# A change to a kernel

A Trainium2 kernel in Tile. Each change is traced through the code before it is run; then its result is given, and at the end why.

## The inputs

From the reference program:

~~~python
D_MODEL = 1024
BATCH = 1
SEQ = 2048
DEPTH = 1
DEC_BATCH = 1
DEC_SEQ = 32
PAST_LEN = 256
CHUNK = 64
D_MIX = D_MODEL
D_CONV = D_MIX // 2
CONV_W = 3
N_HEADS = 4
HEAD_DIM = (D_MIX - D_CONV) // N_HEADS // 2
V_DIM = 2 * HEAD_DIM
QK_W = N_HEADS * 2 * HEAD_DIM
V_W = N_HEADS * V_DIM
IN_COLS = 3 * D_CONV + 2 * QK_W + V_W
SPLITS = (D_CONV, 2 * D_CONV, 3 * D_CONV, 3 * D_CONV + QK_W, 3 * D_CONV + 2 * QK_W)
D_FF = 4 * D_MODEL
PLE_DIM = 256
Q_BLOCK = 128
NEG_INF = -1e30
RMS_EPS = 1e-6
kernel_name = "hymba_conv_diffattn_streaming_step"
_drawn_inputs = setup_inputs
def setup_inputs(seed: int = 0) -> dict:
    key = jax.random.key(seed)
    ks = jax.random.split(key, 25)
    f = jnp.float32
    def nrm(k, shape, scale):
        return jax.random.normal(k, shape, f) * scale
    def gain(k, shape):
        return 1.0 + 0.05 * jax.random.normal(k, shape, f)
    return {
        "x_prompt": nrm(ks[0], (BATCH, SEQ, D_MODEL), 1.0),
        "x_sample": nrm(ks[1], (DEC_BATCH, DEC_SEQ, D_MODEL), 1.0),
        "cache_k": nrm(ks[2], (DEPTH, DEC_BATCH, PAST_LEN, N_HEADS, 2 * HEAD_DIM), 1.0),
        "cache_v": nrm(ks[3], (DEPTH, DEC_BATCH, PAST_LEN, N_HEADS, V_DIM), 1.0),
        "state_conv": nrm(ks[4], (DEPTH, DEC_BATCH, CONV_W - 1, D_CONV), 1.0),
        "p_prompt": nrm(ks[5], (DEPTH, BATCH, SEQ, PLE_DIM), 1.0),
        "p_sample": nrm(ks[6], (DEPTH, DEC_BATCH, DEC_SEQ, PLE_DIM), 1.0),
        "w_in": nrm(ks[7], (DEPTH, D_MODEL, IN_COLS), D_MODEL ** -0.5),
        "w_conv": nrm(ks[8], (DEPTH, CONV_W, D_CONV), CONV_W ** -0.5),
        "b_conv": nrm(ks[9], (DEPTH, D_CONV), 0.02),
        "lambda_q1": nrm(ks[10], (DEPTH, HEAD_DIM), 0.1),
        "lambda_k1": nrm(ks[11], (DEPTH, HEAD_DIM), 0.1),
        "lambda_q2": nrm(ks[12], (DEPTH, HEAD_DIM), 0.1),
        "lambda_k2": nrm(ks[13], (DEPTH, HEAD_DIM), 0.1),
        "g_subln": gain(ks[14], (DEPTH, V_DIM)),
        "w_out": nrm(ks[15], (DEPTH, D_MIX, D_MODEL), D_MIX ** -0.5),
        "g_pre_mix": gain(ks[16], (DEPTH, D_MODEL)),
        "g_post_mix": gain(ks[17], (DEPTH, D_MODEL)),
        "g_pre_mlp": gain(ks[18], (DEPTH, D_MODEL)),
        "g_post_mlp": gain(ks[19], (DEPTH, D_MODEL)),
        "w_up": nrm(ks[20], (DEPTH, D_MODEL, D_FF), D_MODEL ** -0.5),
        "w_down": nrm(ks[21], (DEPTH, D_FF, D_MODEL), D_FF ** -0.5),
        "w_pe": nrm(ks[22], (DEPTH, PLE_DIM, D_MODEL), PLE_DIM ** -0.5),
        "w_pe_gate": nrm(ks[23], (DEPTH, D_MODEL, D_MODEL), D_MODEL ** -0.5),
        "g_pe": gain(ks[24], (DEPTH, D_MODEL)),
    }
def setup_inputs(seed=0):
    import zlib
    import numpy as np
    out = dict(_drawn_inputs(seed))
    spreads = {}
    factors = {'b_conv': 5.308, 'lambda_q1': 200.0, 'lambda_q2': 48.424, 'lambda_k2': 8.0}
    for name, (base, spread) in spreads.items():
        noise = np.random.default_rng([zlib.crc32(name.encode()), seed]).standard_normal(out[name].shape)
        drawn = base * np.exp(spread * noise) if base else spread * noise
        out[name] = __import__('jax').numpy.asarray(drawn.astype(out[name].dtype))
    for name, factor in factors.items():
        out[name] = (out[name] * factor).astype(out[name].dtype)
    return out
~~~

## The kernel

This version passes the check below. Parts that the changes do not touch are left out, as marked.

~~~python
from contextlib import ExitStack
import concourse.bass as bass
import concourse.tile as tile
from concourse import mybir
from concourse.masks import make_identity
from concourse._compat import with_exitstack
F16 = mybir.dt.float16
F32 = mybir.dt.float32
I32 = mybir.dt.int32
AF = mybir.ActivationFunctionType
ALU = mybir.AluOpType
AX = mybir.AxisListType
PSUM = bass.MemoryType.PSUM
DRAM = bass.MemoryType.DRAM
P = 128
D = 1024
FT = D // P
S = 2048
NTG = 4
TG = 512
NH = 4
DS = 32
PAST = 256
NKS = PAST + DS
NFC = 16
EPS = 1e-6
BIG = 3.0e38
EXP_MASK = 0x7F800000
@with_exitstack
def hymba_step_kernel(
    ctx: ExitStack,
    tc: tile.TileContext,
    x_prompt, x_sample, cache_k, cache_v, state_conv, p_prompt, p_sample,
    w_in, w_conv, b_conv, lambda_q1, lambda_k1, lambda_q2, lambda_k2, g_subln,
    w_out, g_pre_mix, g_post_mix, g_pre_mlp, g_post_mlp, w_up, w_down,
    w_pe, w_pe_gate, g_pe,
    y_prompt, y_sample, k_prompt, v_prompt, conv_prompt, k_sample, v_sample, conv_sample,
):
    nc = tc.nc
    V, A, G, T = nc.vector, nc.scalar, nc.gpsimd, nc.tensor
    ld = nc.sync.dma_start
    st = nc.sync.dma_start
    xp = x_prompt[0]
# ... lines 44 to 53 left out
    cst = ctx.enter_context(tc.tile_pool(name="cst", bufs=1))
    dram = ctx.enter_context(tc.tile_pool(name="dram", bufs=1, space=DRAM))
    ptp = ctx.enter_context(tc.tile_pool(name="ptp", bufs=2, space=PSUM))
    pss = ctx.enter_context(tc.tile_pool(name="pss", bufs=1, space=PSUM))
    smb = pss.tile([P, TG], F32, name="smb")
    turn = {"o": 0}
    here = {}
    def small_o():
        k = turn["o"] = turn["o"] + 1
        return smb[:, (k % 4) * P:(k % 4 + 1) * P]
    mixc_d = dram.tile([NH, P, S], F32, name="mixc_d")
    ya_d = dram.tile([NH, 2, P, S], F16, name="ya_d")
    h_d = dram.tile([S, D], F32, name="h_d")
    hs_d = dram.tile([DS, D], F32, name="hs_d")
    def t1(tag, n=1, bufs=None):
        return here["small"].tile([P, n], F32, tag=tag, name=tag, bufs=bufs)
    ident = cst.tile([P, P], F32, name="ident")
    make_identity(nc, ident)
    ones = cst.tile([1, P], F32, name="ones")
    G.memset(ones, 1.0)
    mhalf = cst.tile([P, 1], F32, name="mhalf")
    G.memset(mhalf, -0.5)
    def ts(eng, out, a, s1, op0, s2=None, op1=None):
        if op1 is None:
            eng.tensor_scalar(out=out, in0=a, scalar1=s1, scalar2=None, op0=op0)
        else:
            eng.tensor_scalar(out=out, in0=a, scalar1=s1, scalar2=s2, op0=op0, op1=op1)
    def stt(out, a, s1, b, op0, op1):
        V.scalar_tensor_tensor(out=out, in0=a, scalar=s1, in1=b, op0=op0, op1=op1)
    MUL, ADD, SUB, MAX = ALU.mult, ALU.add, ALU.subtract, ALU.max
    def rstd_of(ss, inv_n, rows=P, eps=EPS, tag="rs"):
        r = t1(tag)
        ts(G, r[:rows], ss[:rows], inv_n, MUL, eps, ADD)
        G.tensor_tensor(out=r[:rows], in0=r[:rows], in1=mhalf[:rows], op=ALU.pow)
        return r
    def cut2(e, x, lo, rows=P):
        if lo is not None:
            ts(V, e[:rows], x[:rows], lo, MAX)
        ts(V, e[:rows].bitcast(I32), e[:rows].bitcast(I32), EXP_MASK, ALU.bitwise_and)
    def inv2(e, k, tag, pool=None, rows=P):
        s = (pool or here["small"]).tile([P, 1], F32, tag="i_" + tag, name="i_" + tag)
        ts(V, s[:rows].bitcast(I32), e[:rows].bitcast(I32), -1.0, MUL, float((254 + k) << 23), ADD)
        return s
    def absmax(x, tag="am"):
        m = t1(tag)
        V.tensor_reduce(out=m[:x.shape[0]], in_=x, op=MAX, axis=AX.XY if len(x.shape) == 3 else AX.X,
                        apply_absolute_value=True)
        return m
    def max_row(m):
        pt = ptp.tile([P, TG], F32, tag="tp", name="pmx")[0:1, :P]
        T.transpose(pt, m, ident)
        mx = t1("p2mx")
        V.tensor_reduce(out=mx[:1], in_=pt, op=MAX, axis=AX.X)
        return mx
    def max_all(mx, tag, lo, pool=None):
        pb = ptp.tile([P, TG], F32, tag="tp", name="pmb")[:, 0:1]
        T.matmul(pb, ones, mx[:1], start=True, stop=True)
        e = (pool or here["small"]).tile([P, 1], F32, tag="e_" + tag, name="e_" + tag)
        cut2(e, pb, lo)
        return e
    def absval(o, x):
        stt(o, x, -1.0, x, MUL, MAX)
    def prod(a, b, tag, c=1.0, pool=None):
        o = (pool or here["small"]).tile([P, 1], F32, tag=tag, name=tag)
        ts(G, o, a, b, MUL, c, MUL)
        return o
    def split(hi, lo, src, scale):
        A.activation(out=hi, in_=src, func=AF.Copy, scale=scale)
        stt(lo, src, scale, hi, MUL, SUB)
    def split_in_place(hi, lo, src, scale):
        ts(G, src, src, scale, MUL, 1.0, MUL)
        A.activation(out=hi, in_=src, func=AF.Copy, scale=1.0)
        G.tensor_tensor(out=lo, in0=src, in1=hi, op=SUB)
    def transpose_tile(src, rows, nf, hi, lo, scale=1.0):
        for f0 in range(0, nf, 4):
            n = min(4, nf - f0)
            pt = ptp.tile([P, TG], F32, tag="tp", name="ptr")
            for i in range(n):
                T.transpose(pt[:, i * rows:(i + 1) * rows], src[:rows, (f0 + i) * P:(f0 + i + 1) * P], ident[:rows, :rows])
            split(hi[:, f0:f0 + n, :], lo[:, f0:f0 + n, :], pt[:, :n * rows].rearrange("p (i c) -> p i c", c=rows), scale)
    def scaled_gain(pool, src, name, k):
        g = pool.tile([P, src.shape[0]], F32, name=name)
        ld(out=g, in_=src.partition_broadcast(P))
        return (g,) + gain_scale(g, name, k)
    def gain_scale(g, name, k):
        e = cst.tile([P, 1], F32, name=name + "_e")
        cut2(e, absmax(g), 2.0 ** -20)
        s = inv2(e, k, name, cst)
        i = cst.tile([P, 1], F32, name=name + "_i")
        ts(V, i, e, 2.0 ** -k, MUL)
        return e, s, i
    s_put = ExitStack()
    s12 = ExitStack()
    def right(name, **kw):
        return s12.enter_context(tc.tile_pool(name=name, side="right", **kw))
    put = s_put.enter_context(tc.tile_pool(name="put", bufs=1))
# ... lines 150 to 155 left out
    plin = ctx.enter_context(tc.tile_pool(name="plin", bufs=2, space=PSUM))
    psc = s12.enter_context(tc.tile_pool(name="psc", bufs=1, space=PSUM))
    uh = put.tile([P, FT, S], F16, name="uh")
    ul = put.tile([P, FT, S], F16, name="ul")
    ush = put.tile([P, FT, DS], F16, name="ush")
    usl = put.tile([P, FT, DS], F16, name="usl")
    mix_s = cst.tile([P, NH, DS], F32, name="mix_s")
    yas_h = cst.tile([P, NH, DS], F16, name="yas_h")
    yas_l = cst.tile([P, NH, DS], F16, name="yas_l")
    mconv = cst.tile([P, NH * (NTG + 1)], F32, name="mconv")
    nlam = cst.tile([P, 1], F32, name="nlam")
    alam = cst.tile([P, 1], F32, name="alam")
    wcv = cst.tile([P, 3, NH], F32, name="wcv")
    bcv = cst.tile([P, NH], F32, name="bcv")
    hist = cst.tile([P, 2, NH], F32, name="hist")
    gsa = cst.tile([P, 1], F32, name="gsa")
    gain = {}
    def lin():
        return plin.tile([P, TG], F32, tag="mm", name="lin")
    def cols(tg):
        return slice(tg * TG, (tg + 1) * TG)
    class Chunk:
        def __init__(self, grp, j):
            self.grp, self.j, self.done, self.pool = grp, j, 0, None
        def step(self):
            self.done += 1
            getattr(self, "s%d" % self.done)()
        def s1(self):
            c0 = self.grp * 512 + self.j * P
            self.sg = ring.tile([P, FT, P], F32, tag="stg", bufs=2, name="stg")
            ld(out=self.sg, in_=win[:, c0:c0 + P].rearrange("(t p) c -> p t c", p=P))
        def s2(self):
            self.m = absmax(self.sg)
        def s3(self):
            self.mx = max_row(self.m)
        def s4(self):
            self.e = max_all(self.mx, "w", 2.0 ** -30)
            self.sw = inv2(self.e, 14, "w")
            self.iw = prod(self.e, gain["isu"], "iw", 2.0 ** -14)
        def s5(self):
            pool = self.pool or ring
            w = self.w = pool.tile([P, 2, FT, P], F16, tag="wq" if self.grp == 3 else "whl",
                                   bufs=1 if self.pool else 2, name="whl")
            split(w[:, 0], w[:, 1], self.sg, self.sw)
    STEPS = 5
    GQ, GK, GV, GC, GX, GB = 3, 4, 5, 1, 2, 0
    order = [Chunk(*c) for c in (
        (GC, 0), (GX, 0), (GQ, 0), (GK, 0), (GV, 0),
        (GB, 0), (GQ, 1), (GK, 1), (GV, 1),
        (GC, 1), (GX, 1), (GB, 1), (GQ, 2), (GK, 2), (GV, 2),
        (GC, 2), (GX, 2), (GB, 2), (GQ, 3), (GK, 3), (GV, 3),
        (GC, 3), (GX, 3), (GB, 3))]
    place = {(c.grp, c.j): k for k, c in enumerate(order)}
    nxt = {"k": 0}
    def prepare(limit):
        k = nxt["k"]
        if k > limit or k >= len(order):
            return False
        c = order[k]
        if c.done == 1 and k + 1 < len(order) and order[k + 1].done == 0:
            order[k + 1].step()
        c.step()
        if c.done == STEPS:
            nxt["k"] += 1
        return True
    def ready(k):
        while nxt["k"] <= k:
            prepare(k)
    def proj_fm(w, tg, parts=1):
        ps = lin()
        n = TG if tg < NTG else DS
        m = n // parts
        for i in range(parts):
            for ft in range(FT):
# ... lines 230 to 234 left out
                T.matmul(o, w[:, 1, ft], rh[:, ft, c], start=False, stop=(ft == FT - 1))
                if (parts == 1 and tg < NTG and ft % 2 and ft < FT - 1) or (parts > 1 and ft == FT - 1):
                    yield
        return ps[:, :n]
    heads = [dict() for _ in range(NH)]
    def k_group(c, tg, parts=1):
        j, h = c.j, heads[c.j]
        if tg == 0:
            h["ks"] = [pkv[j % 2].tile([P, S], F16, tag=f"ks{m}", name=f"ks{m}") for m in range(2)]
            h["ek"] = cst.tile([P, 1], F32, tag=f"ek{j % 2}", name="ek")
            h["swk"] = cst.tile([P, 1], F32, tag=f"swk{j % 2}", name="swk")
            G.tensor_copy(h["ek"], c.e)
            G.tensor_copy(h["swk"], c.sw)
            q_scales(order[place[GQ, j]])
        ks = h["ks"]
        ps = yield from proj_fm(c.w, tg, parts)
        n = ps.shape[-1]
        if tg < NTG:
            kf = misc.tile([P, TG], F32, tag="kvo", bufs=3, name="kf")
        else:
            kf = misc.tile([P, DS], F32, tag=f"kfs{j % 2}", name="kfs")
            h["kfs"] = kf
        A.activation(out=kf, in_=ps, func=AF.Copy, scale=c.iw)
        if tg == NTG:
            yield
            pt = ptp.tile([P, TG], F32, tag="tp", name="ptk")
            kt = misc.tile([P, TG], F32, tag="kvo", bufs=3, name="kt")
            T.transpose(pt[:DS, :P], kf, ident)
            A.copy(kt[:DS, :P], pt[:DS, :P])
            st(out=ko[:, j * P:(j + 1) * P], in_=kt[:DS, :P])
# ... lines 265 to 272 left out
        pt = ptp.tile([P, TG], F32, tag="tp", name="ptk")
        kt = misc.tile([P, TG], F32, tag="kvo", bufs=3, name="kt")
        for i in range(4):
            T.transpose(pt[:, i * P:(i + 1) * P], kf[:, i * P:(i + 1) * P], ident)
        A.copy(kt, pt)
        st(out=kp[cc, j * P:(j + 1) * P].rearrange("(i p) d -> p i d", p=P), in_=kt.rearrange("p (i d) -> p i d", d=P))
    def v_group(c, tg, parts=1):
        j, h, w = c.j, heads[c.j], c.w
        if tg == 0:
            h["k0"] = prod(c.sw, gain["su"], f"k0_{j % 2}", 2.0 ** -6, cst)
            h["vhl"] = pkv[j % 2].tile([P, 2, S // P, P], F16, tag="vhl", name="vhl")
        vhl = h["vhl"]
# ... lines 285 to 297 left out
        if tg == NTG:
            h["vfs"] = misc.tile([DS, P], F32, tag=f"vfs{j % 2}", name="vfs")
# ... lines 300 to 302 left out
        vt = misc.tile([P, TG], F32, tag="kvo", bufs=3, name="vt")
# ... lines 304 to 307 left out
    def q_scales(c):
        j, h = c.j, heads[c.j]
        h["iwq"] = cst.tile([P, 1], F32, tag=f"iwq{j % 2}", name="iwq")
        G.tensor_copy(h["iwq"], c.iw)
        a_ = prod(c.sw, h["swk"], "dd_a", 2.0 ** -37)
        a_ = prod(a_, gain["su"], "dd_b")
        h["dd"] = prod(a_, gain["su"], f"dd{j % 2}", 1.0, cst)
        a_ = prod(c.e, h["ek"], "id_a", 2.0 ** 9)
        a_ = prod(a_, gain["isu"], "id_b")
        h["idd"] = prod(a_, gain["isu"], f"idd{j % 2}", 1.0, cst)
        if j > 0:
            h["ratio"] = prod(h["dd"], heads[j - 1]["idd"], f"rat{j % 2}", 0.25, cst)
    def proj_q(j, tg):
        h, cq = heads[j], order[place[GQ, j]]
        ps = yield from proj_fm(cq.w, tg)
        if tg == NTG:
            h["qfs"] = misc.tile([P, DS], F32, tag=f"qfs{j % 2}", name="qfs")
            A.activation(out=h["qfs"], in_=ps, func=AF.Copy, scale=h["iwq"])
            return
        qs = pq.tile([P, 4, TG], F16, tag="qs", bufs=3, name="qs")
# ... lines 328 to 338 left out
    def c_group(c, tg, parts=1):
        if tg == 0:
            cz[0] = misc.tile([P, 2 + S], F32, tag="cz", bufs=1, name="cz")
            cz[1] = misc.tile([P, 2 + DS], F32, tag="czs", bufs=1, name="czs")
            G.memset(cz[0][:, 0:2], 0.0)
            G.tensor_copy(cz[1][:, 0:2], hist[:, :, c.j])
        ps = yield from proj_fm(c.w, tg, parts)
        A.activation(out=cz_out(tg), in_=ps, func=AF.Copy, scale=c.iw)
    def cz_out(tg):
        return cz[0][:, 2 + tg * TG:2 + (tg + 1) * TG] if tg < NTG else cz[1][:, 2:]
    def x_group(c, tg, parts=1):
        ps = yield from proj_fm(c.w, tg, parts)
        o = cz_out(tg)
        stt(o, ps, c.iw, o, MUL, MUL)
    def b_group(c, tg, parts=1):
# ... lines 354 to 356 left out
        yt = misc.tile([P, TG], F32, tag="kvo", bufs=3, name="yt")
# ... lines 358 to 364 left out
        k = j * (NTG + 1) + tg
        V.tensor_reduce(out=mconv[:, k:k + 1], in_=o, op=MAX, axis=AX.X, apply_absolute_value=True)
        if tg < NTG:
            st(out=mixc_d[j, :, cols(tg)], in_=o)
# ... lines 369 to 371 left out
    GROUP = {GK: k_group, GV: v_group, GC: c_group, GX: x_group, GB: b_group}
    def run_chunk(*which):
        k = place[which]
        ready(k)
        limit = k + 1
        if limit < len(order) and order[limit].grp == GQ:
            limit += 1
        for tg in range(NTG + 1):
            yield from GROUP[order[k].grp](order[k], tg)
            prepare(limit)
            if limit > k + 1:
                prepare(limit)
            yield
        while prepare(limit):
            pass
    def all_of(gen):
        for _ in gen:
            pass
# ... lines 390 to 397 left out
        G.tensor_tensor(out=sgc[:rows], in0=sg[:rows], in1=c[:rows], op=MUL)
# ... lines 399 to 405 left out
    def subnorm(o, kk, out, rows=P):
        jk = pq.tile([P, P], F16, tag="jko", bufs=1, name="jko")
        ss = t1("sso")
        A.activation(out=jk[:rows], in_=o, func=AF.Square, accum_out=ss[:rows])
        r = t1("rso")
        ts(G, r[:rows], ss[:rows], 1.0 / P, MUL, kk[:rows], ADD)
        G.tensor_tensor(out=r[:rows], in0=r[:rows], in1=mhalf[:rows], op=ALU.pow)
        ts(V, out, o, r[:rows], MUL)
    def sample_attention(j):
        h = heads[j]
        big = misc.tile([P, 2 + S], F32, tag="cz", bufs=1, name="sbig")
# ... lines 417 to 420 left out
        bia = big[:DS, 1472:1760]
        ld(out=ck, in_=ckk[:, j * P:(j + 1) * P].rearrange("(i p) d -> p i d", p=P))
        ld(out=cv, in_=cvv[:, j * P:(j + 1) * P].rearrange("(i p) d -> p i d", p=P))
        G.iota(bia.bitcast(I32), pattern=[[-1, NKS]], base=PAST, channel_multiplier=1)
        V.tensor_copy(bia, bia.bitcast(I32))
# ... lines 426 to 428 left out
        pt = ptp.tile([P, TG], F32, tag="tp", name="ptc")
        for i in range(2):
            T.transpose(pt[:, i * P:(i + 1) * P], ck[:, i, :], ident)
        V.tensor_copy(kT[:, :PAST], pt[:, :PAST])
        V.tensor_copy(kT[:, PAST:], h["kfs"])
        yield
        z = []
        for m, s_ in ((0, s1), (1, s2)):
            ps = psc.tile([P, TG], F32, tag="sc", bufs=3, name="scs")
            r = slice(64 * m, 64 * m + 64)
            T.matmul(ps[:DS, :NKS], h["qfs"][r], kT[r], start=True, stop=True)
            mx, nm, zz = t1("mxs"), t1("nms"), t1(f"zs{m}")
            V.tensor_tensor_reduce(out=s_, in0=ps[:DS, :NKS], in1=bia, scale=0.125, scalar=-BIG,
                                   op0=ADD, op1=MAX, accum_out=mx[:DS])
            ts(G, nm[:DS], mx[:DS], -1.0, MUL)
            A.activation(out=s_, in_=s_, func=AF.Exp, bias=nm[:DS], accum_out=zz[:DS])
            z.append(zz)
        yield
        sg, sgc, kk = weights_of(z[0], z[1], None, DS)
# ... lines 448 to 450 left out
        pt = ptp.tile([P, TG], F32, tag="tp", name="pta")
        for i in range(3):
            n = P if i < 2 else DS
            T.transpose(pt[:n, i * DS:(i + 1) * DS], s1[:, i * P:i * P + n], ident[:DS, :DS])
        V.tensor_copy(aT[:, 0:2, :], pt[:, 0:2 * DS].rearrange("p (i d) -> p i d", d=DS))
        V.tensor_copy(aT[:DS, 2, :], pt[:DS, 2 * DS:3 * DS])
        yield
        pt = ptp.tile([P, TG], F32, tag="tp", name="pos")
# ... lines 459 to 465 left out
        pt = ptp.tile([P, TG], F32, tag="tp", name="pty")
        T.transpose(pt[:, :DS], ys, ident[:DS, :DS])
        split(yas_h[:, j, :], yas_l[:, j, :], pt[:, :DS], gsa)
    class Unit:
        def __init__(self, j, qb, idx):
            self.idx = idx
            self.j, self.qb, self.nk = j, qb, (qb + 1) * P
            self.chunks = [(c, min(TG, self.nk - c)) for c in range(0, self.nk, TG)]
        def scores(self):
# ... lines 475 to 477 left out
            for m in range(2):
                s_ = att.tile([P, S], F32, tag="s", bufs=4, name=f"s{m}")
                prev = None
                for c0, w_ in self.chunks:
                    ps = psc.tile([P, TG], F32, tag="sc", bufs=3, name="sc")
                    kc = h["ks"][m][:, c0:c0 + w_]
                    T.matmul(ps[:, :w_], qs[:, 2 * m, q], kc, start=True, stop=False)
                    T.matmul(ps[:, :w_], qs[:, 2 * m + 1, q], kc, start=False, stop=True)
                    mx = t1("mx")
                    b0 = S - nk + c0
# ... lines 488 to 491 left out
                    if c0 + w_ == nk:
                        nm, zz = t1("nm"), t1(f"z{m}")
                        ts(G, nm, prev, -1.0, MUL)
                        A.activation(out=s_[:, :nk], in_=s_[:, :nk], func=AF.Exp, bias=nm, accum_out=zz)
                        self.s.append(s_)
                        self.z.append(zz)
                    yield
        def weigh(self):
            self.sg, self.sgc, self.kk = weights_of(self.z[0], self.z[1], heads[self.j]["k0"])
        def values(self):
# ... lines 502 to 505 left out
            def av(c0, w_, at):
                for i in range(w_ // P):
                    kb = c0 // P + i
                    a_ = slice(i * P, (i + 1) * P)
                    T.matmul(po, at[:, 0, a_], vhl[:, 0, kb], start=(kb == 0), stop=False)
                    T.matmul(po, at[:, 0, a_], vhl[:, 1, kb], start=False, stop=False)
                    T.matmul(po, at[:, 1, a_], vhl[:, 0, kb], start=False, stop=(kb == nkb - 1))
# ... lines 513 to 518 left out
            for c0, w_ in self.chunks:
                pt = ptp.tile([P, TG], F32, tag="tp", name="pta")
                for i in range(w_ // P):
                    T.transpose(pt[:, i * P:(i + 1) * P], s1[:, c0 + i * P:c0 + (i + 1) * P], ident)
                at = att.tile([P, 2, TG], F16, tag="at", bufs=3, name="at")
                split(at[:, 0, :w_], at[:, 1, :w_], pt[:, :w_], 2.0 ** 14)
                ats.append((c0, w_, at))
                yield
                if len(ats) > 1:
                    av(*ats[-2])
            if len(self.chunks) == 1:
                yield
            av(*ats[-1])
            qi = self.qb % 4
            if self.idx % 4 == 0:
                yg_of[0] = att.tile([P, 4, P], F32, tag="yg", bufs=1, name="yg")
            self.yg = yg_of[0]
            subnorm(po, self.kk, self.yg[:, qi, :])
        def store(self):
            if self.idx % 4 != 3:
                return
            yg, tg = self.yg, self.qb // 4
            pt = ptp.tile([P, TG], F32, tag="tp", name="pty")
            for i in range(4):
                T.transpose(pt[:, i * P:(i + 1) * P], yg[:, i, :], ident)
            yt = att.tile([P, 2, TG], F16, tag="yhl", bufs=1, name="yhl")
            split(yt[:, 0], yt[:, 1], pt, gsa)
            st(out=ya_d[self.j, :, :, cols(tg)].rearrange("i p t -> p i t"), in_=yt)
    yg_of = {}
    with tc.tile_pool(name="p1", bufs=1, side="right") as p1:
        def load_x(t):
            rows = P if t < S // P else DS
            xt = p1.tile([P, D], F32, tag="xt", bufs=7, name="xt")
            ld(out=xt[:rows], in_=xp[t * P:(t + 1) * P] if t < S // P else xs)
            return xt, rows
        def sum_x(xt, rows):
            jk = p1.tile([P, D], F16, tag="jk", bufs=1, name="jk")
            ss = t1("ss")
            A.activation(out=jk[:rows], in_=xt[:rows], func=AF.Square, accum_out=ss[:rows])
            return rstd_of(ss, 1.0 / D, rows)
        def norm_x(xt, rows, rs):
            stt(xt[:rows], xt[:rows], rs[:rows], g1[:rows], MUL, MUL)
        def turn_x(t, xt, rows):
            if t < S // P:
                c = slice(t * P, (t + 1) * P)
                transpose_tile(xt, rows, FT, uh[:, :, c], ul[:, :, c], gain["su"])
            else:
                transpose_tile(xt, rows, FT, ush, usl, gain["su"])
        order[1].pool = p1
        loaded = [load_x(0)]
        order[0].step()
        g1 = p1.tile([P, D], F32, name="g1")
        ld(out=g1, in_=g_pre_mix[0].partition_broadcast(P))
        loaded += [load_x(1)]
        order[1].step()
        loaded += [load_x(2), load_x(3)]
        def small_loads():
            ldx = ld
            lam = []
            for i, (a_, b_) in enumerate(((lambda_q1, lambda_k1), (lambda_q2, lambda_k2))):
                la = p1.tile([P, 64], F32, tag=f"la{i}", name="la")
                lb = p1.tile([P, 64], F32, tag=f"lb{i}", name="lb")
                ldx(out=la, in_=a_[0].partition_broadcast(P))
                ldx(out=lb, in_=b_[0].partition_broadcast(P))
                lam.append((la, lb))
            for w in range(3):
                ldx(out=wcv[:, w, :], in_=w_conv[0][w].rearrange("(t p) -> p t", p=P))
            for w in range(2):
                ldx(out=hist[:, w, :], in_=state_conv[0, 0][w].rearrange("(t p) -> p t", p=P))
            ldx(out=bcv, in_=b_conv[0].rearrange("(t p) -> p t", p=P))
            ldx(out=gsa, in_=g_subln[0].rearrange("(p o) -> p o", o=1))
            yield
            le = []
            for la, lb in lam:
                V.tensor_tensor(out=la, in0=la, in1=lb, op=MUL)
                sm_, ex = t1("lsum"), t1("lexp")
                V.tensor_reduce(out=sm_, in_=la, op=ADD, axis=AX.X)
                A.activation(out=ex, in_=sm_, func=AF.Exp)
                le.append(ex)
            V.tensor_tensor(out=nlam, in0=le[1], in1=le[0], op=SUB)
            ts(V, nlam, nlam, -0.2, ADD)
            absval(alam, nlam)
            ts(V, gsa, gsa, 0.8, MUL)
            gs, _, sa, gain["isa"] = scaled_gain(p1, g_subln[0], "g3", 10)
            gain["sa"] = sa
            ts(V, gsa, gsa, sa, MUL)
        later = small_loads()
        NT = S // P + 1
        rs = {}
        groups = None
        ET = mybir.EngineType
        with tc.manual_schedule(engines={ET.PE, ET.Activation, ET.DVE}):
            for t in range(-3, NT):
                if t + 6 < NT and t + 6 >= len(loaded):
                    loaded.append(load_x(t + 6))
                if 0 <= t + 2 < NT:
                    norm_x(*loaded[t + 2], rs[t + 2])
                if 0 <= t + 1 < NT:
                    turn_x(t + 1, *loaded[t + 1])
                if 0 <= t + 3 < NT:
                    rs[t + 3] = sum_x(*loaded[t + 3])
                if t == -2:
                    while order[0].done < 3:
                        order[0].step()
                    _, gain["su"], gain["isu"] = gain_scale(g1, "g1", 9)
                    ready(0)
                    next(later, None)
                if t == -1:
                    ready(1)
                if t < 0:
                    continue
                if t % 4 == 0:
                    groups = [g(c, t // 4, 4 if t < S // P else 1) for g, c in ((c_group, order[0]), (x_group, order[1]))]
                for g in groups:
                    next(g, None)
                if t % 4 == 3 or t == NT - 1:
                    for g in groups:
                        all_of(g)
                if t == 5:
                    next(later, None)
                if 5 < t < 14:
                    prepare(3)
    att = right("att", bufs=1, reuse_waits="tile")
    bias = att.tile([P, S], F32, tag="bias", bufs=1, name="bias")
    def set_bias(j):
        h = heads[j]
        if j == 0:
            G.iota(bias.bitcast(I32), pattern=[[-1, S]], base=S - P, channel_multiplier=1)
            V.tensor_copy(bias, bias.bitcast(I32))
            absval(bias, bias)
            neg = t1("negd")
            ts(G, neg, h["dd"], -0.25, MUL)
            ts(V, bias, bias, neg, MUL)
        else:
            ts(V, bias, bias, h["ratio"], MUL)
        G.memset(bias[0:64, S - 64:S], -BIG)
    wo, out_scale = {}, {}
    ROWS = [4, 5, 6, 7, 0, 1, 2, 3]
    wmax = cst.tile([P, FT], F32, name="wmax")
    def w_out_load():
        sgs = out_scale["sgs"] = []
        a, b = pkv
        for r in range(FT):
            pool, tag, bufs = ((a, "ks0", 1), (a, "ks1", 1), (a, "vhl", 1), None, (ring, "stg", 2), (ring, "stg", 2),
                               (ring, "wq", 2), (ring, "whl", 2))[r] or (a, None, 1)
            if tag == "vhl":
                pair = a.tile([P, 2, D], F32, tag=tag, name="wst")
            if r in (2, 3):
                sg = pair[:, r - 2]
            else:
                sg = pool.tile([P, D], F32, tag=tag, bufs=bufs, name="wst")
            ld(out=sg, in_=w_out[0][r * P:(r + 1) * P])
            sgs.append(sg)
            yield
            V.tensor_reduce(out=wmax[:, r:r + 1], in_=sg, op=MAX, axis=AX.X, apply_absolute_value=True)
    def w_out_scales():
        mc = t1("mcv")
# ... lines 676 to 681 left out
        out_scale["sc"] = inv2(ec, 14, "mc", cst)
        alpha = prod(ec, gain["sa"], "alpha", 2.0 ** -14)
        G.tensor_tensor(out=wc, in0=wc, in1=alpha, op=MUL)
        V.tensor_tensor(out=wc, in0=wc, in1=wa, op=MAX)
# ... lines 686 to 688 left out
        out_scale["aswo"] = prod(alpha, swo, "aswo", 1.0, cst)
        out_scale["io"] = prod(eo, gain["isa"], "io", 2.0 ** -14, cst)
        out_scale["io2"] = prod(out_scale["io"], out_scale["io"], "io2", 1.0 / D, cst)
    def w_out_split():
        s_put.close()
        here["small2"] = ctx.enter_context(tc.tile_pool(name="sml2", bufs=4, reuse_waits="tile"))
        here["pw"] = ctx.enter_context(tc.tile_pool(name="pw", bufs=1, reuse_waits="tile"))
        for r in ROWS:
            w = wo[r] = wtile()
            (split if r % 2 else split_in_place)(w[:, 0], w[:, 1], out_scale["sgs"][r], out_scale["aswo" if r < 4 else "swo"])
    def wtile():
        return here["pw"].tile([P, 2, D], F16, tag="w", bufs=8, name="w")
    def stage():
        return here["pw"].tile([P, 2, D], F32, tag="stg", bufs=3, name="stg")
    def between(j):
# ... lines 704 to 711 left out
        else:
# ... lines 713 to 718 left out
            for _ in run_chunk(GB, j):
                next(maxima, None)
                yield
            all_of(maxima)
# ... lines 723 to 728 left out
    NFILL = {0: 62, 1: 97, 2: 97, 3: 94}
    FAST = {0: 16, 1: 16, 2: 16, 3: 9}
    all_of(run_chunk(GK, 0))
    all_of(run_chunk(GV, 0))
    all_of(proj_q(0, 0))
    ready(place[GB, 0])
    last = before = None
    def weave(u, last, fills, nfill):
        points = len(u.chunks) * 2 if u else 0
        if last:
            points += len(last.chunks) + 1 + (len(last.chunks) == 1)
        state = {"p": 0, "f": 0}
        def step():
            state["p"] += 1
            while state["f"] < nfill * state["p"] // points:
                state["f"] += 1
                for f in fills:
                    next(f, None)
        if u:
            for _ in u.scores():
                step()
        if last:
            last.weigh()
            for _ in last.values():
                step()
        while state["p"] < points:
            step()
    for j in range(NH):
        set_bias(j)
        fill = between(j)
        count = done = 0
        for idx in range(S // P):
            qb = idx if j < NH - 1 else S // P - 1 - idx
            tg = qb // 4
            if idx % 4 == 0:
# ... lines 764 to 766 left out
                elif j + 1 < NH:
                    ready(place[GQ, j + 1])
                    qfill = proj_q(j + 1, 0 if j + 1 < NH - 1 else NTG - 1)
            u = Unit(j, qb, idx)
            want = min(NFILL[j] * (idx + 1) // FAST[j], NFILL[j])
            if qfill is not None:
                next(qfill, None)
            weave(u, last, [fill], want - done)
            done = want
            if idx % 4 == 3 and qfill is not None:
                all_of(qfill)
            if before:
# ... lines 779 to 787 left out
    pmm = ctx.enter_context(tc.tile_pool(name="pmm", bufs=3, space=PSUM, reuse_waits="tile"))
    EARLY = 6
    def mm():
        k = turn["m"] = turn.get("m", -1) + 1
        return (plin if k < EARLY or (k - EARLY) % 5 > 2 else pmm).tile([P, TG], F32, tag="mm", name="mm")
    def sample_fm(w, rs, rh, rl):
        ps = mm()
        for dt in range(FT):
            o = ps[:, dt * DS:(dt + 1) * DS]
            c = slice(dt * P, (dt + 1) * P)
            for r in rs:
                T.matmul(o, w[r][:, 0, c], rh(r), start=(r == rs[0]), stop=False)
                T.matmul(o, w[r][:, 0, c], rl(r), start=False, stop=False)
                T.matmul(o, w[r][:, 1, c], rh(r), start=False, stop=(r == rs[-1]))
        sb = here["small"].tile([P, FT, DS], F32, tag="sfm", bufs=1, name="sfm")
        A.copy(sb, ps[:, :FT * DS].rearrange("p (t d) -> p t d", d=DS))
        return back(sb)
    def back(sb):
        res = []
        for hf in range(2):
            pb = mm()
            for i in range(4):
                T.transpose(pb[:DS, i * P:(i + 1) * P], sb[:, hf * 4 + i, :], ident)
            res.append(pb[:DS])
        return res
    def token_mm(w, rs, lh, ll):
        ps = [mm(), mm()]
        hs = [slice(0, TG), slice(TG, D)]
        for r in rs:
            for i in range(2):
                T.matmul(ps[i], lh(r), w[r][:, 0, hs[i]], start=(r == rs[0]), stop=False)
            for i in range(2):
                T.matmul(ps[i], lh(r), w[r][:, 1, hs[i]], start=False, stop=False)
            for i in range(2):
                T.matmul(ps[i], ll(r), w[r][:, 0, hs[i]], start=False, stop=(r == rs[-1]))
        return ps
    TGS = [3, 2, 1, 0]
    s4 = ExitStack()
    u2 = {}
    for tg in TGS:
        pu2 = s4.enter_context(tc.tile_pool(name=f"pu2_{tg}", bufs=1, reuse_waits="tile"))
        u2[tg] = pu2.tile([P, 2, FT, TG], F16, name=f"u2_{tg}")
    u2sh = here["pw"].tile([P, FT, DS], F16, name="u2sh")
    u2sl = here["pw"].tile([P, FT, DS], F16, name="u2sl")
    class Piece:
        def __init__(self, fc, up):
            self.fc, self.up, self.done = fc, up, 0
        def step(self):
            self.done += 1
            getattr(self, "s%d" % self.done)()
        def s1(self):
            self.sg = stage()
            if self.up:
                ld(out=self.sg.rearrange("p i c -> p (i c)").rearrange("p (t c) -> p t c", c=256),
                   in_=w_up[0][:, self.fc * 256:(self.fc + 1) * 256].rearrange("(t p) c -> p t c", p=P))
            else:
                ld(out=self.sg, in_=w_down[0][self.fc * 256:(self.fc + 1) * 256].rearrange("(i p) c -> p i c", p=P))
        def s2(self):
            self.m = absmax(self.sg)
        def s3(self):
            self.mx = max_row(self.m)
        def s4(self):
            t = "u" if self.up else "d"
            self.e = max_all(self.mx, t, 2.0 ** -30)
            self.sw = inv2(self.e, 14, t)
        def s5(self):
            self.w = [wtile(), wtile()]
            for i in range(2):
                split_in_place(self.w[i][:, 0], self.w[i][:, 1], self.sg[:, i], self.sw)
    pieces = []
    for fc in range(NFC):
        pieces += [Piece(fc, True), Piece(fc, False)]
    def make(k, n):
        while pieces[k].done < n:
            pieces[k].step()
    with tc.tile_pool(name="p3", bufs=1, side="right", reuse_waits="tile") as p3, \
            tc.tile_pool(name="p3x", bufs=3, side="right", reuse_waits="tile") as p3x, \
            tc.tile_pool(name="p3b", bufs=1, side="right", reuse_waits="tile") as p3b:
        gbc = p3.tile([P, D], F32, name="gbc")
# ... lines 867 to 870 left out
        def load_mix(tg):
            mx = {}
            for r in ROWS:
                t = (p3b if TGS.index(tg) % 2 else p3).tile([P, 2, TG], F16, tag="mx", bufs=8, name="mx")
                if r < 4:
                    cf = p3.tile([P, TG], F32, tag="cf", bufs=2, name="cf")
                    i = ld(out=cf, in_=mixc_d[r, :, cols(tg)])
                    loads.setdefault(tg, i.ins)
                    split(t[:, 0], t[:, 1], cf, sc)
                else:
                    ld(out=t, in_=ya_d[r - 4, :, :, cols(tg)].rearrange("i p t -> p i t"))
                mx[r] = t
            return mx
        def post(ps, rows, xsrc, hdst):
            xt = p3.tile([P, D], F32, tag="xt", bufs=2, name="xt")
            ld(out=xt[:rows], in_=xsrc)
            jk = p3.tile([P, TG], F16, tag="jk", bufs=1, name="jk")
            sq = t1("sq", 2)
            for i in range(2):
                A.activation(out=jk[:rows], in_=ps[i][:rows], func=AF.Square, accum_out=sq[:rows, i:i + 1])
            rs = t1("rs3")
            G.tensor_tensor(out=rs[:rows], in0=sq[:rows, 0:1], in1=sq[:rows, 1:2], op=ADD)
            ts(G, rs[:rows], rs[:rows], io2[:rows], MUL, EPS, ADD)
            G.tensor_tensor(out=rs[:rows], in0=rs[:rows], in1=mhalf[:rows], op=ALU.pow)
            G.tensor_tensor(out=rs[:rows], in0=rs[:rows], in1=io[:rows], op=MUL)
            ht = p3.tile([P, D], F32, tag="ht", bufs=2, name="ht")
            for i in range(2):
                c = slice(i * TG, (i + 1) * TG)
                stt(ht[:rows, c], ps[i][:rows], rs[:rows], gbc[:rows, c], MUL, MUL)
            V.tensor_tensor(out=ht[:rows], in0=ht[:rows], in1=xt[:rows], op=ADD)
            st(out=hdst, in_=ht[:rows])
            ss = t1("ss3")
            xh = p3x.tile([P, D], F32, tag="xh", name="xh")
            A.activation(out=xh[:rows], in_=ht[:rows], func=AF.Square, accum_out=ss[:rows])
            rs = rstd_of(ss, 1.0 / D, rows, tag="rs4")
            stt(xh[:rows], ht[:rows], rs[:rows], g2[:rows], MUL, MUL)
            return xh
        wait = []
        def turn_h(n):
            while len(wait) > n:
                t, xh = wait.pop(0)
                if t < S // P:
                    c = slice(t % 4 * P, (t % 4 + 1) * P)
                    transpose_tile(xh, P, FT, u2[t // 4][:, 0, :, c], u2[t // 4][:, 1, :, c], su2)
                else:
                    transpose_tile(xh, DS, FT, u2sh, u2sl, su2)
        mxs = {TGS[0]: load_mix(TGS[0])}
        for k, tg in enumerate(TGS):
            mx = mxs[tg]
            for i in range(4):
# ... lines 921 to 923 left out
                turn_h(2)
                wait.append((t, post(ps, P, xp[t * P:(t + 1) * P], h_d[t * P:(t + 1) * P])))
                if i == 1 and k + 1 < NTG:
                    mxs[TGS[k + 1]] = load_mix(TGS[k + 1])
                if k == 3 and i == 0:
                    ps = sample_fm(wo, ROWS, lambda r: msh[:, r, :] if r < 4 else yas_h[:, r - 4, :],
                                   lambda r: msl[:, r, :] if r < 4 else yas_l[:, r - 4, :])
                    turn_h(2)
                    wait.append((S // P, post(ps, DS, xs, hs_d)))
            if k == 2:
                with tc.issue_after(loads[TGS[2]]):
                    for n in range(3):
                        make(n, 2)
                msh = p3.tile([P, NH, DS], F16, name="msh")
                msl = p3.tile([P, NH, DS], F16, name="msl")
# ... lines 939 to 946 left out
    s5 = ExitStack()
    pacc = ctx.enter_context(tc.tile_pool(name="pacc", bufs=1, side="right", reuse_waits="tile"))
    acc = [pacc.tile([P, D], F32, name=f"acc{t}") for t in range(S // P)]
    accs = pacc.tile([P, FT, DS], F32, name="accs")
    p4 = s5.enter_context(tc.tile_pool(name="p4", bufs=1, side="right", reuse_waits="tile"))
    def mlp(fc):
# ... lines 953 to 962 left out
        def up(tg):
            n = TG if tg < NTG else DS
            hl = p4.tile([P, 2, 2, TG], F16, tag="ff", bufs=2, name="ff")
            for f in range(2):
# ... lines 967 to 975 left out
                r = p4.tile([P, TG], F32, tag="r", bufs=2, name="r")
# ... lines 977 to 981 left out
        def accumulate(o, ps):
            if fc == 0:
                ts(V, o, ps, idn, MUL)
            else:
                stt(o, ps, idn, o, MUL, ADD)
# ... lines 987 to 1022 left out
    TILES = [tg * 4 + i for tg in TGS for i in range(4)]
    TILES.insert(3, S // P)
    def embed_load():
# ... lines 1026 to 1032 left out
        for w, r in rest:
            t = here["pw"].tile([P, D], F32, tag="w", bufs=8, name="wtmp")
# ... lines 1035 to 1037 left out
        m = emb["m"] = cst.tile([P, 2, 8], F32, name="emax")
# ... lines 1039 to 1041 left out
    def embed_scale():
        for g, n, k in ((0, 8, "g"), (1, 2, "p")):
            mx = t1("emx")
            V.tensor_reduce(out=mx, in_=emb["m"][:, g, :n], op=MAX, axis=AX.X)
            e = emb["e" + k] = max_all(max_row(mx), "w" + k, 2.0 ** -30, cst)
            emb["s" + k + "_"] = inv2(e, 14, "w" + k, cst)
        emb["wg"] = []
    def embed_split(n=4):
        for r in range(len(emb["wg"]), n):
            w = wtile()
            (split_in_place if r % 2 else split)(w[:, 0], w[:, 1], emb["sg"][r], emb["sg_"])
            emb["wg"].append(w)
    def embed_prepare():
        p5 = emb["p5"] = [ctx.enter_context(tc.tile_pool(name=f"p5{n}", bufs=1, reuse_waits="tile")) for n in "abcd"]
        tmp = []
        for i, (w, r) in enumerate(emb["rest"]):
            t = p5[0].tile([P, D], F32, tag="e5" if i < 2 else "sig", bufs=2, name="wtmp")
# ... lines 1059 to 1061 left out
        gb2 = emb["gb2"] = p5[1].tile([P, D], F32, name="gb2")
        gb3 = emb["gb3"] = p5[1].tile([P, D], F32, name="gb3")
        ld(out=gb2, in_=g_post_mlp[0].partition_broadcast(P))
        ld(out=gb3, in_=g_pe[0].partition_broadcast(P))
# ... lines 1066 to 1068 left out
        for r in range(2):
            w = p5[3].tile([P, 2, D], F16, tag=f"wp{r}", name="wp")
# ... lines 1071 to 1073 left out
    def tokscale(x, rows, n, junk):
        ss = t1("ss5")
        A.activation(out=junk, in_=x, func=AF.Square, accum_out=ss[:rows])
        e = rstd_of(ss, 1.0, rows, eps=1e-30, tag="ts_e")
        cut2(e, e, None, rows)
        inv = inv2(e, -14, "ts", rows=rows)
        s_ = t1("ts_s")
        ts(G, s_[:rows], e[:rows], 2.0 ** 14, MUL)
        return s_, inv
    def prep(t):
# ... lines 1084 to 1086 left out
        ht = p5[1].tile([P, D], F32, tag="ht5", bufs=2, name="ht5")
        ld(out=ht[:rows], in_=h_d[c] if t < S // P else hs_d)
        pt = p5[2].tile([P, 256], F32, tag="pt5", bufs=4, name="pt5")
        ld(out=pt[:rows], in_=pp[c] if t < S // P else psam)
# ... lines 1091 to 1098 left out
        xt = p5[2].tile([P, D], F32, tag="xt5", bufs=2, name="xt5")
        ss = t1("ss6")
        A.activation(out=xt[:rows], in_=ff, func=AF.Square, accum_out=ss[:rows])
        rs = rstd_of(ss, 1.0 / D, rows, tag="rs6")
# ... lines 1103 to 1106 left out
        jk = p5[2].tile([P, 256], F32, tag="jkp", bufs=1, name="jkp")
# ... lines 1108 to 1113 left out
    def turn5(t):
        p5 = emb["p5"]
        ff, xt, pt, ih, ip, rows = emb[t]
        hh = p5[3].tile([P, 2, FT, P], F16, tag="hh", bufs=2, name="hh")
        ph = p5[3].tile([P, 2, 2, P], F16, tag="ph", bufs=2, name="ph")
        transpose_tile(pt, rows, 2, ph[:, 0, :, :rows], ph[:, 1, :, :rows])
        transpose_tile(xt, rows, FT, hh[:, 0, :, :rows], hh[:, 1, :, :rows])
        emb[t] += (hh, ph)
    def gate(t, then):
        p5 = emb["p5"]
        ff, xt, pt, ih, ip, rows, hh, ph = emb[t]
# ... lines 1125 to 1128 left out
        e_ = p5[0].tile([P, D], F32, tag="e5", bufs=2, name="e5")
# ... lines 1130 to 1134 left out
        sig = p5[0].tile([P, D], F32, tag="sig", bufs=2, name="sig")
# ... lines 1136 to 1141 left out
        rs = rstd_of(ss, 1.0 / D, rows, tag="rs7")
# ... lines 1143 to 1153 left out
_INS = ['x_prompt', 'x_sample', 'cache_k', 'cache_v', 'state_conv', 'p_prompt', 'p_sample',
# ... lines 1155 to 1157 left out
_OUTS = [((1, 2048, 1024), 'float32'), ((1, 32, 1024), 'float32'),
         ((1, 1, 2048, 4, 128), 'float32'), ((1, 1, 2048, 4, 128), 'float32'), ((1, 1, 2, 512), 'float32'),
         ((1, 1, 32, 4, 128), 'float32'), ((1, 1, 32, 4, 128), 'float32'), ((1, 1, 2, 512), 'float32')]
def kernel(**inputs):
# ... lines 1162 to 1168 left out
    for name in _INS:
        a = _np.ascontiguousarray(inputs[name])
        arrays[f"in_{name}_dram"] = a
        args.append(nc.dram_tensor(f"in_{name}_dram", a.shape, _mybir.dt.from_np(a.dtype), kind="ExternalInput").ap())
    for i, (shape, dtype) in enumerate(_OUTS):
        dt = _mybir.dt.from_np(_np.dtype(dtype))
        args.append(nc.dram_tensor(f"out_{i}_dram", shape, dt, kind="ExternalOutput").ap())
# ... lines 1176 to 1180 left out
~~~

## The check

Each version is built for the chip and then run in the instruction-level simulator with its race detector on. The run must end, and the outputs must be finite and agree with the reference within bounds. A version can fail by a data race, a semaphore race, a deadlock, NaN or inf, wrong values, a read of memory that it has not written, or a refusal by the build. The simulator fills memory that was never written with NaN and refuses most reads of bytes that still belong to an earlier tile. Tile gives a tile its slot at its first write; tiles of one tag take their slots in the order in which the code first writes them, while other ready work may be reordered; a deadlock over slots is found when the kernel is built.

## Change 1, to the kernel above

~~~diff
--- before.py
+++ after.py
@@ -566,12 +566,11 @@
                 transpose_tile(xt, rows, FT, ush, usl, gain["su"])
         order[1].pool = p1
         loaded = [load_x(0)]
-        order[0].step()
         g1 = p1.tile([P, D], F32, name="g1")
         ld(out=g1, in_=g_pre_mix[0].partition_broadcast(P))
-        loaded += [load_x(1)]
+        order[0].step()
         order[1].step()
-        loaded += [load_x(2), load_x(3)]
+        loaded += [load_x(t) for t in range(1, 7)]
         def small_loads():
             ldx = ld
             lam = []
@@ -608,36 +607,62 @@
         groups = None
         ET = mybir.EngineType
         with tc.manual_schedule(engines={ET.PE, ET.Activation, ET.DVE}):
-            for t in range(-3, NT):
-                if t + 6 < NT and t + 6 >= len(loaded):
-                    loaded.append(load_x(t + 6))
-                if 0 <= t + 2 < NT:
-                    norm_x(*loaded[t + 2], rs[t + 2])
-                if 0 <= t + 1 < NT:
-                    turn_x(t + 1, *loaded[t + 1])
-                if 0 <= t + 3 < NT:
-                    rs[t + 3] = sum_x(*loaded[t + 3])
-                if t == -2:
-                    while order[0].done < 3:
-                        order[0].step()
-                    _, gain["su"], gain["isu"] = gain_scale(g1, "g1", 9)
-                    ready(0)
-                    next(later, None)
-                if t == -1:
-                    ready(1)
-                if t < 0:
-                    continue
+            first, second = order[0], order[1]
+            def summed(t):
+                rs[t] = sum_x(*loaded[t])
+            def normed(t):
+                norm_x(*loaded[t], rs[t])
+            def turned(t):
+                turn_x(t, *loaded[t])
+            summed(0)
+            normed(0)
+            first.step()
+            _, gain["su"], gain["isu"] = gain_scale(g1, "g1", 9)
+            first.step()
+            first.step()
+            turned(0)
+            summed(1)
+            first.step()
+            normed(1)
+            groups = [c_group(first, 0, 4), x_group(second, 0, 4)]
+            next(groups[0])
+            second.step()
+            summed(2)
+            turned(1)
+            second.step()
+            second.step()
+            normed(2)
+            second.step()
+            nxt["k"] = 2
+            next(groups[0])
+            next(groups[1])
+            turned(2)
+            summed(3)
+            normed(3)
+            next(groups[1])
+            summed(4)
+            for t in range(2, NT):
+                if len(loaded) < NT:
+                    loaded.append(load_x(len(loaded)))
+                if t + 2 < NT:
+                    normed(t + 2)
+                if t + 1 < NT:
+                    turned(t + 1)
+                if t + 3 < NT:
+                    summed(t + 3)
                 if t % 4 == 0:
-                    groups = [g(c, t // 4, 4 if t < S // P else 1) for g, c in ((c_group, order[0]), (x_group, order[1]))]
+                    groups = [g(c, t // 4, 4 if t < S // P else 1) for g, c in ((c_group, first), (x_group, second))]
                 for g in groups:
                     next(g, None)
                 if t % 4 == 3 or t == NT - 1:
                     for g in groups:
                         all_of(g)
-                if t == 5:
+                if t in (2, 6):
                     next(later, None)
                 if 5 < t < 14:
                     prepare(3)
+                if t >= 14 and order[4].done < 4:
+                    prepare(4)
     att = right("att", bufs=1, reuse_waits="tile")
     bias = att.tile([P, S], F32, tag="bias", bufs=1, name="bias")
     def set_bias(j):
~~~

### Trace

1. The diff hunk by hunk.
- Hunk 1, loads: `g1` is loaded before `order[0].step()` (s1, tag `stg`) and `order[1].step()` (s1). Seven `xt` tiles, 0 to 6, are loaded up front.
- Hunk 2, prologue: the trips t = -3 to 1 become hand-written calls of `summed`, `normed`, `turned`, `first.step()`, `second.step()` and `next(groups[...])`, with `nxt["k"] = 2` among them. They touch `ss`, `rs`, tag `tp`, `uh`/`ul`, the `mm` PSUM tiles of `plin`, `cz`, `czs` and `hist`.
- Hunk 2, loop: it starts at t = 2. `next(later, None)` moves from t = -2 and t = 5 to t = 2 and t = 6.
- Hunk 2, end: `prepare(4)` is added for t >= 14 while `order[4].done < 4`.

2. The `xt` slots. The tag has `bufs=7`, and tiles 0 to 6 fill it. At t = 2, `len(loaded)` is 7, so tile 7 is loaded and needs slot 0. Its last reader is `turned(0)`, traced earlier in the prologue. At t = 3 tile 8 takes the slot of tile 1, read last by `turned(1)`. At t = 11 tile 16 is loaded, and `len(loaded)` reaches 17 = NT. Every load follows the trace of the last reader it waits for.

3. The steps of the two chunks. `first` has done = 1 after s1. The prologue gives it s2, then s3 and s4 after `gain_scale`, then s5 after `summed(1)`. s4 reads `gain["isu"]`, which the line `_, gain["su"], gain["isu"] = gain_scale(g1, "g1", 9)` has set by then. `second` gets s2, then s3 and s4, then s5 after `normed(2)`: four steps, done = 5. `nxt["k"] = 2` matches this state. Its weights go to `p1` through `order[1].pool = p1`, set before s5.

4. Does each part of the first groups read a turned tile? With `parts=4`, `proj_fm` yields after each part. c part 0 follows `turned(0)`; c part 1 follows `turned(1)`; x part 0 follows `turned(1)` and s5 of `second`; x part 1 follows `turned(2)`. At t = 2 both do part 2, with `uh` columns 256 to 383 written by `turned(2)`. At t = 3 both do part 3, after `turned(3)` in trip 2. `all_of` finishes c before x, so `stt(o, ps, c.iw, o, MUL, MUL)` reads a written `cz`. Each group holds one of the two `mm` buffers of `plin`. Some matmul lines of `proj_fm` are left out, so this covers only the order of calls.

5. The norm chain in the loop. At t = 2, `normed(4)` uses `rs[4]` from `summed(4)`, `turned(3)` follows `normed(3)`, and `summed(5)` comes last. At t = 14 these are `normed(16)`, `turned(15)` and no sum. At t = 15 `turned(16)` fills `ush`/`usl`, which the groups of t = 16 read. All rows are produced before use.

6. The first `next(groups[0])` runs the head of `c_group`, because a generator body runs at its first `next`. With tg = 0 it allocates `cz[0]` and `cz[1]`, and executes `G.memset(cz[0][:, 0:2], 0.0)` and `G.tensor_copy(cz[1][:, 0:2], hist[:, :, c.j])` before it enters `proj_fm`. Who has written `hist` by then? The tile comes from `hist = cst.tile([P, 2, NH], F32, name="hist")`, a declaration without data. Its printed writer is `ldx(out=hist[:, w, :], in_=state_conv[0, 0][w]...)` inside `small_loads`.

7. `later = small_loads()` only makes the generator. Before the change, `next(later, None)` at t = -2 issued those loads, and the groups began at t = 0. After it, the first `next(later, None)` is under `if t in (2, 6)`, inside the loop that starts at t = 2. `next(groups[0])` stands in the prologue, before that loop. The copy of `hist[:, :, 0]` is therefore traced before both DMA writes.

8. Could the tracking of dependences repair the order? Dependences follow the access history in code order, so a write traced after the read is a write-after-read: the DMA waits for the copy, and the copy never waits for the DMA. `hist` has no data at the copy, and nor has it a slot from a first write. The engine of the copy is GpSimd, outside the manual schedule, but freedom to reorder does not reverse the edge. The copy puts unwritten bytes into `cz[1][:, 0:2]`, the history columns of the sample convolution for head group 0. The copies for later chunks, traced after t = 2, are sound.

9. The other tiles of `small_loads`. `wcv` and `bcv` belong to the convolution, in `b_group`, whose lines are partly left out; `b_group` runs after this block. `gsa` and `gain["sa"]` are complete after the second `next` at t = 6, before `split(..., gsa)` and `w_out_scales`. `nlam` and `alam` are written there too, before any attention. Only `hist` is read too soon.

10. `prepare` and the `stg` slots. From t = 6 to 13 there are eight calls: chunk 2 takes s1 to s5 in five, with s1 of chunk 3 inside the second. Calls six to eight take chunk 3 through s2, s3 and s4, with s1 of chunk 4 in the sixth. t = 14 does s5 of chunk 3. t = 15 does s1 of chunk 5 and s2 of chunk 4; t = 16 does s3 of chunk 4. Live `stg` tiles never exceed two, since chunk 2 was split before chunk 4 loaded and chunk 3 before chunk 5. `whl` in `ring` holds chunks 0 and 3, two slots; chunk 4 is split only in `run_chunk`, after chunk 0 is finished. No cycle follows.

11. Weighing. One fault is certain on every schedule: `G.tensor_copy(cz[1][:, 0:2], hist[:, :, c.j])` reads `hist` before anything has written it. It stands early in the program, ahead of any value comparison. It could also be seen as the NaN that it would copy, or as a refusal during the build over a tile without a slot, but the underlying event is a read of unwritten memory. The slot, chunk and norm orders elsewhere close. The forecast is a failure by a read of memory never written.

Verdict before the run: it reads memory that it has not written, or goes out of bounds (chance of passing: 3 in 100).

### Result

The version read memory that it had not written, or went out of bounds.

~~~text
RuntimeError: Attempt to read data for sbuf tensor hist_119 (id: 21) accessed memory that's uninitialized
~~~

## Trying a fix

Steps 6 to 8 found this fault: `hist_119` is the tile `hist`, which `G.tensor_copy(cz[1][:, 0:2], hist[:, :, c.j])` reads before `small_loads` fills it. A repair must trace the first `next(later, None)` before `next(groups[0])`, still behind the `xt` loads.

~~~diff
--- before.py
+++ after.py
@@ -625,4 +625,5 @@
             first.step()
             normed(1)
+            next(later, None)
             groups = [c_group(first, 0, 4), x_group(second, 0, 4)]
             next(groups[0])
@@ -658,5 +659,5 @@
                     for g in groups:
                         all_of(g)
-                if t in (2, 6):
+                if t == 6:
                     next(later, None)
                 if 5 < t < 14:
~~~

Both DMAs into `hist` are now traced before the GpSimd copy, which therefore waits for them. The loads need only fresh tiles, so they add no wait on a slot, and `p1` keeps the same tiles. The second half of `small_loads` stays at t = 6. What remains is a second fault hidden behind the first, in the new prologue or in `prepare(4)`, through the left-out pool sizes; the printed counts close, so a pass is likely. Chance of passing: 88 in 100.

The patched version passed the check.

The run confirms that the reordered loads end the fault; it was not run on a chip. The patch cures it: the copy now waits for both writes. "A repair must trace the first `next(later, None)`" asks too much: only the two `hist` DMAs have to be traced before the copy, whether ahead of the `xt` loads or behind them, so issuing them alone before `next(groups[0])` would do. The patch gives up holding back the first small loads until t = 2. The run does not test each regrouped prologue line alone.

## Why change 1 failed

The deciding rule is program order in the code: dependences follow the order in which accesses are traced, and making a generator traces none of its body. A write traced after a read can only be ordered behind it.

The starting kernel was protected by `next(later, None)` at t == -2, before its groups were first made at t = 0.

On a chip the copy would take whatever bytes lay in `hist`, so the two history columns of `cz[1]` would be wrong for head group 0. They likely reach the sample convolution in `b_group`, whose lines are partly left out; not run.

The trace in hindsight. The forecast of a failure was right, and for the real cause. Steps 6 to 8 decided it, and they hold.

The result settles the doubt left in step 11: the event appeared as an uninitialized read in the simulator, not as a build refusal or a NaN. The patched version's pass agrees with the slot, chunk and norm orders of steps 2 to 5 and 10. Step 4 rested partly on left-out lines of `proj_fm`, and step 9 on left-out lines of `b_group`; both said so.

To carry over. When a prologue is unrolled and work moves ahead of a loop, list what each generator reads at each `next`, its first included, and check that the write of what it reads is traced before that read, not behind another generator's later `next`.
